# A change to a kernel

A Trainium2 kernel in raw Bass. Each change is traced through the code before it is run; then its result is given, and at the end why.

## The inputs

From the reference program:

~~~python
D_MODEL = 1024
BATCH = 1
SEQ = 128
DEPTH = 1
DEC_BATCH = 1
DEC_SEQ = 512
PAST_LEN = 128
GRID_W = 64
HEAD_DIM = 64
N_Q_HEADS = 8
N_KV_HEADS = 2
GQA_GROUP = N_Q_HEADS // N_KV_HEADS
D_ATTN = N_Q_HEADS * HEAD_DIM
D_KV = N_KV_HEADS * HEAD_DIM
RWKV_HEAD = 64
N_RWKV_HEADS = 8
D_RWKV = N_RWKV_HEADS * RWKV_HEAD
DECAY_LORA = 32
AAA_LORA = 32
GATE_LORA = 96
D_RWKV_IN = 3 * D_RWKV + 2 * DECAY_LORA + 2 * AAA_LORA + GATE_LORA
D_IN = D_ATTN + 2 * D_KV + D_RWKV_IN
D_MIX = D_ATTN + D_RWKV
RWKV_SPLITS = [D_RWKV, 2 * D_RWKV, 3 * D_RWKV, 3 * D_RWKV + 2 * DECAY_LORA, 3 * D_RWKV + 2 * DECAY_LORA + 2 * AAA_LORA]
N_GROUPS = 4
EXPERTS_PER_GROUP = 4
N_EXPERTS = N_GROUPS * EXPERTS_PER_GROUP
TOP_K_FINE = 2
D_EXPERT = 512
Q_BLOCK = 128
ROPE_THETA = 10000.0
NORM_EPS = 1e-6
GN_EPS = 64e-5
DECAY_SCALE = 0.6065306597
kernel_name = 'hymba_gqa_rwkv7_hmoe_diffusion_step'
~~~

The reference program's inputs, by name, type and shape:

~~~text
x_prompt: float32 [1, 128, 1024]
x_sample: float32 [1, 512, 1024]
cache_k: float32 [1, 1, 128, 2, 64]
cache_v: float32 [1, 1, 128, 2, 64]
state_rwkv: float32 [1, 1, 2, 8, 64, 64]
c: float32 [1, 1024]
c_ctx: float32 [1024]
w_mod: float32 [1, 1024, 6144]
b_mod: float32 [1, 6144]
norm1_g: float32 [1, 1024]
norm2_g: float32 [1, 1024]
w_in: float32 [1, 1024, 2528]
mu_shift: float32 [1, 2, 1760]
q_norm_g: float32 [1, 64]
k_norm_g: float32 [1, 64]
w0: float32 [1, 2, 512]
w_lora_up: float32 [1, 2, 32, 512]
a0: float32 [1, 2, 512]
a_lora_up: float32 [1, 2, 32, 512]
g_lora_up: float32 [1, 96, 512]
k_k: float32 [1, 512]
k_a: float32 [1, 512]
r_k: float32 [1, 8, 64]
ln_x_g: float32 [1, 512]
ln_x_b: float32 [1, 512]
w_out: float32 [1, 1024, 1024]
router_c: float32 [1, 1024, 4]
router_c_b: float32 [1, 4]
router_f: float32 [1, 1024, 16]
router_f_b: float32 [1, 16]
exp_gate: float32 [1, 16, 1024, 512]
exp_up: float32 [1, 16, 1024, 512]
exp_down: float32 [1, 16, 512, 1024]
~~~

## The kernel

This version passes the check below. Parts that the changes do not touch are left out, as marked.

~~~python
from contextlib import ExitStack
import numpy as np
import concourse.bass as bass
from concourse import mybir
F32 = mybir.dt.float32
I32 = mybir.dt.int32
ACT = mybir.ActivationFunctionType
ALU = mybir.AluOpType
AX = mybir.AxisListType
P = 128
D = 1024
KT = D // P
T_CTX, T_LAT = 128, 512
T = T_CTX + T_LAT
NTT = T // P
# ... lines 16 to 19 left out
D_QKV = D_ATTN + 2 * D_KV
PAST = 128
D_RWKV = 512
NC4 = D_RWKV // P
LORA_IN = 128
GATE_LORA = 96
NET = 14
C = 64
NCH = T // C
DS = 0.6065306597
NG, EPG, NE = 4, 4, 16
# ... lines 31 to 43 left out
_CONST = {}
# ... lines 45 to 113 left out
        self.eng, self.sem, self.n = eng, sem, 0
# ... lines 115 to 118 left out
def build(nc, x_prompt, x_sample, cache_k, cache_v, state_rwkv, c, c_ctx, w_mod, b_mod, norm1_g, norm2_g, w_in,
# ... lines 120 to 123 left out
    with ctx:
        phase_sems = []
        def sem(name):
            one = nc.alloc_semaphore(name)
            phase_sems.append(one)
            return one
        top = [0]
        arena = ctx.enter_context(nc.sbuf_tensor("arena", [P, 53000], F32))
        ps = ctx.enter_context(nc.psum_tensor("ps", [P, 8, 512], F32))
        def view(at, *shape):
            n = int(np.prod(shape))
            assert at + n <= 53000, (at, n)
            v = arena[:, at:at + n]
            if len(shape) == 1:
                return v
            names = "abcdef"[:len(shape)]
            return v.rearrange("p (%s) -> p %s" % (" ".join(names), " ".join(names)), **dict(zip(names, shape)))
# ... lines 141 to 155 left out
        mask_s = view(_CONST["bsel"][0], 2, 2, 2 * C)
# ... lines 157 to 164 left out
        LORA_AT = top[0]
# ... lines 166 to 183 left out
        CB = top[0]
# ... lines 185 to 187 left out
        R = CB + NET * T + NTT * D_QKV
# ... lines 189 to 211 left out
        z_set, z_done = sem("ztile_set"), nc.alloc_semaphore("zero_done")
# ... lines 213 to 218 left out
        E_ORDER = [12, 13] + list(range(4, 12)) + list(range(4))
# ... lines 220 to 314 left out
        def width_of(e):
            return P if e < NET - 1 else GATE_LORA
        CHM = R + 4 * T + T + PAST
        chm = view(CHM, 2, NCH, NC4, 4, C)
        at = CHM + 8 * NC4 * T
        sigT = view(at, 2, NTT, D_RWKV)
        prob_c, probT_c = view(at, 2, 4, P), view(at + 8 * P, 2, 4, P); at += 2 * NTT * D_RWKV
# ... lines 322 to 324 left out
        negmax, rsum, rinv = view(at, 40), view(at + 40, 40), view(at + 80, 40); at += 120
# ... lines 326 to 328 left out
        prob = view(LORA_AT, 2, 640)
        A_, R_, B_, K_ = range(4)
        def side_of(z, j):
# ... lines 332 to 337 stand in the diff
             "rk_ok", "bo_mm", "bo_ok", "kkb_mm", "kk_ok", "sigw_ok", "al_mm", "siga_ok", "kf_ok", "cs_mm", "exps_ok", "bk_ok", "a_ok", "ops_done", "st_bo"))
        (xs_mm, cmax_ok, cexp_ok, cnorm_ok, ct_mm, ct_ok, cpv_mm, s_mm, max_ok, exp_ok, inv_ok, pt_mm, pt_ok, pv_mm, ev_ok, at_ok,
         dve2) = (sem(n) for n in (
             "ctx_s_mm", "ctx_max_ok", "ctx_exp_ok", "ctx_norm_ok", "ctx_turn_mm", "ctx_turn_ok", "ctx_pv_mm", "s_mm", "max_ok",
             "exp_ok", "inv_ok", "pt_mm", "pt_ok", "pv_mm", "ev_ok", "at_ok", "dve2"))
        st_aT, st_last = [sem("st_attn0"), sem("st_attn1")], nc.alloc_semaphore("st_attn_last")
# ... lines 344 to 370 left out
        NHEAD = 2 * NC4
        def chunk_at(z, s):
            f, n = (0, N_CTX) if s < N_CTX else (N_CTX, NCH - N_CTX)
            i = s - f
            return f + i if z == 0 else f + n - 1 - i
        def rows(v, p):
            return v[64 * p:64 * p + 64]
# ... lines 378 to 393 left out
        def diag_out(act, to, banks, e0):
            return act.activation(to.rearrange("q c (p m) -> q p m c", p=2)[:, :, 4 * e0:4 * e0 + 8, :],
                                  ps[:, banks, 0:256].rearrange("q p (m c) -> q p m c", m=8), ACT.Copy, scale=-1.0)
        def solve(dve, ch, lo, hi):
            O = diagonal(Of)
            for i in range(lo, hi):
                pr = prod[:, :, 0:i, 0:i]
                column = Msf.rearrange("p (b x) -> p b x", b=2)[:, :, i:32 * i:32]
                ch(dve.tensor_tensor(pr, column.unsqueeze(2).to_broadcast([P, 2, i, i]),
                                     O[:, :, 0:i, 0:i].rearrange("p b j c -> p b c j"), ALU.mult))
                ch(dve.tensor_reduce(O[:, :, i, 0:i], pr, AX.X, ALU.add))
        MX0, MS0, OF0, PROD0 = (CB + n for n in (0, 1024, 2080, 3136))
# ... lines 406 to 412 stand in the diff
        def weighted_keys(dve, c4):
# ... lines 414 to 419 stand in the diff
                for tt in range(NTT):
                    src_x = x_prompt[0] if tt == 0 else x_sample[0, (tt - 1) * P:tt * P, :]
                    sp.dma_start(xs[:, tt, :], src_x).then_inc(ld_x[tt], 16)
                for n, (what, slot) in enumerate(order1):
                    src, w = chunk_of(what)
                    if held_by[what]:
                        kind, j = held_by[what]
                        if kind == "mod":
                            sp.wait_ge(modrow_mm, j + 1)
                        elif kind == "qkv":
                            sp.wait_ge(qkv_mm, 2 * NTT)
                        elif kind == "rw":
                            sp.wait_ge(rw_mm, 2 + 4 * RW_ORDER.index(j))
                        else:
                            sp.wait_ge(mod2_mm, j + 1)
                    sp.dma_start(ring_of(what)[:, :, 0:w], src).then_inc(ld_ring[slot], 16)
                    if n == 7:
                        sp.dma_start(const[:, EARLY_CONST:], consts[:, EARLY_CONST:NCONST]).then_inc(ld_const2, 16)
                        sp.wait_ge(z_set, 1)
                    for e in ZERO_BEHIND.get(n, ()):
                        zero_region(sp, e, ztile)
                sp.wait_ge(kv_ok, NTT)
                sp.wait_ge(qn_ok, 1)
                sp.dma_start(new_cache_v[0, 0].rearrange("s h d -> s (h d)"), vv[:, 0, :]).then_inc(st_cv, 16)
                sp.dma_start(new_cache_k[0, 0].rearrange("s h d -> s (h d)"), qn[:, 0, 512:640]).then_inc(kc_out, 16)
                for g in range(2):
                    sp.wait_ge(row_ok, g + 1)
                    for cc in range(2):
                        sp.dma_start(mod_d[cc, 2048 * g:2048 * (g + 1)].rearrange("(j n) -> j n", n=512),
                                     mrow2[4 * cc:4 * cc + 4, g, :]).then_inc(st_row[g], 16)
                sp.wait_ge(st_cv, 16)
                sp.wait_ge(kc_out, 16)
            @block.gpsimd
            def _(pool):
                pool.memset(cond32, 0.0).then_inc(cond_zero, 1)
                pool.memset(shift_c, 0.0).then_inc(shift_zero, 1)
                pool.memset(raw, 0.0).then_inc(raw_zero, 1)
                pool.memset(ztile, 0.0).then_inc(z_set, 1)
                pool.wait_ge(col_mm, 1)
                for dst, src in small_mu:
                    pool.dma_start(dst, src, allow_slow_non_contiguous=True).then_inc(ld_mu, 16)
                pool.wait_ge(shifted_k, 1)
                for dst, src in small:
                    pool.dma_start(dst, src, allow_slow_non_contiguous=True).then_inc(ld_small, 16)
                for z in range(2):
                    pool.dma_start(lora_w[64 * z:64 * z + 32, :], w_lora_up[0, z]).then_inc(ld_small, 16)
                    pool.dma_start(lora_w[64 * z + 32:64 * z + 33, :], w0[0, z].unsqueeze(0)).then_inc(ld_small, 16)
                    for g in range(2):
                        pool.dma_start(lora_a[64 * g + 32 * z:64 * g + 32 * z + 32, :], a_lora_up[0, z]).then_inc(ld_small, 16)
                for g in range(2):
                    for cc in range(2):
                        pool.dma_start(brow2[4 * cc:4 * cc + 4, g, :], b_mod[0, 2048 * (1 + g):2048 * (2 + g)].rearrange(
                            "(j n) -> j n", n=512)).then_inc(ld_brow[g], 16)
                pool.wait_ge(hT_mm, NTT)
                pool.memset(g2row[0:8, :], 1.0).then_inc(g2_ones, 1)
                pool.wait_ge(g2_ones, 1)
                for cc in range(2):
                    pool.dma_start(g2row[4 * cc:4 * cc + 2, :], norm2_g[0].rearrange("(j n) -> j n", n=512)).then_inc(ld_g2, 16)
            @block.scalar
            def _(act):
# ... lines 480 to 484 left out
                def mod_copy(j):
# ... lines 486 to 488 left out
                    act.activation(modrow[:, j % 2, :], ps[:, 4 + j, :], ACT.Copy).then_inc(mod_cp, 1)
# ... lines 490 to 495 left out
                def h_turned(tt):
                    act.wait_ge(hT_mm, tt + 1)
                    b = 2 * (tt % 2)
                    act.activation(hT[:, :, tt * P:(tt + 1) * P],
                                   ps[:, b:b + 2, :].rearrange("p b (k t) -> p (b k) t", t=P), ACT.Copy).then_inc(hT_ok, 1)
                def q_out(tt):
                    act.wait_ge(qkv_mm, 2 * tt + 1)
                    act.activation(qk[:, tt, 0:512], ps[:, 4 + 2 * (tt % 2), :], ACT.Copy).then_inc(q_ok, 1)
                def low_out(n):
                    m, e = width_of(E_ORDER[n]), E_ORDER[n]
                    act.wait_ge(rw_mm, n + 1)
                    for cc, (raw_at, t0, bank, w) in enumerate(((1, 0, 2 + n, T_CTX), (130, T_CTX, n, T_LAT))):
                        act.activation(raw[0:m, n, raw_at:raw_at + w], ps[0:m, bank, 0:w], ACT.Identity, bias=low_c[0:m, n, cc:cc + 1])
                        ins = act.activation(rws[0:m, e, t0:t0 + w], ps[0:m, bank, 0:w], ACT.Identity, bias=low_m[0:m, n, cc:cc + 1],
                                             scale=mu_c0[0:m, e:e + 1])
                    ins.then_inc(raw_ok, 1)
# ... lines 512 to 583 left out
            def _(dve):
# ... lines 585 to 627 left out
                def low_shift():
                    dve.wait_ge(lowc_mm, 1)
                    for i, m in enumerate((LORA_IN, GATE_LORA)):
                        ch(dve.tensor_copy(low_c[0:m, i], ps[0:m, 3, T_CTX + 2 * i:T_CTX + 2 * i + 2]))
                        ins = dve.tensor_scalar(low_m[0:m, i], low_c[0:m, i], mu_c0[0:m, E_ORDER[i]:E_ORDER[i] + 1], None, ALU.mult)
# ... lines 633 to 635 left out
                def mixed(n):
# ... lines 637 to 640 left out
                    for k, off in ((0, 0), (1, 2)):
                        for (a, b), base in (((0, T_CTX), 0), ((T_CTX, T), T_CTX + 1)):
                            ins = dve.scalar_tensor_tensor(o[:, a:b], r_[:, base + off:base + off + b - a],
# ... lines 644 to 688 left out
                def turned_heads(tt):
# ... lines 690 to 708 left out
                    for k in range(4):
                        ins = dve.tensor_tensor(o4[:, :, k, :], x4[:, :, k ^ 1, :],
# ... lines 711 to 745 left out
            def _(pe):
# ... lines 747 to 848 left out
                def beside_last(k):
                    if k == 3:
                        reduce_rows(1)
                        pe.wait_ge(raw_ok, NET - 1)
# ... lines 853 to 898 left out
            @block.sync
            def _(sp):
                sp.wait_ge(z_again, 1)
                for e in ZERO_LATE:
                    zero_region(sp, e, zrow)
                sp.dma_start(xg_d[SPARE_ROW:, :].rearrange("p (h n) -> p h n", n=512), zrow.unsqueeze(1).to_broadcast([P, 2, 512])).then_inc(z_done, 16)
                sp.dma_start(yg_d[STORED * P:, :].rearrange("(p b) (h n) -> p (b h) n", p=P, n=512),
                             zrow.unsqueeze(1).to_broadcast([P, 4, 512])).then_inc(z_done, 16)
                sp.wait_ge(z_done, 16 * (NE + 2))
            @block.gpsimd
            def _(pool):
                for u in range(2):
                    pool.wait_ge(st_row[u], 32)
                pool.memset(zrow, 0.0).then_inc(z_again, 1)
# ... lines 913 to 918 stand in the diff
                    pe.wait_ge(rk_ok, c4 + 1)
                    if c4:
                        pe.wait_ge(bo_ok, c4)
                    else:
                        pe.wait_ge(raw_ok, NET)
# ... lines 924 to 956 left out
                def scores(i):
                    L, j = PAIRS2[i]
                    if i:
                        pe.wait_ge(exp_ok, 2 * i)
# ... lines 961 to 977 left out
                def turn(i, g):
                    n = 2 * i + g
                    pe.wait_ge(exp_ok, n + 1)
# ... lines 981 to 993 left out
                def values(i):
                    L, j = PAIRS2[i]
                    pe.wait_ge(pt_ok, 2 * i + 2)
                    if i:
                        pe.wait_ge(ev_ok, i)
# ... lines 999 to 1002 left out
                    mm.then_inc(pv_mm, 1)
# ... lines 1004 to 1026 left out
                for i in range(NP2):
# ... lines 1028 to 1031 left out
                    if i == NP2 - 1:
                        pe.wait_ge(ops_done, 2 * NC4)
                        pe.wait_ge(exp_ok, 2 * NP2)
                        for n in range(4):
                            diag_blocks(pe, n, (n - n % 2, n - n % 2 + 1), n % 2).then_inc(first_mm, 1)
                    if i < NP2 - 2:
                        running_sums(1 + i // 2, i % 2)
                    else:
# ... lines 1040 to 1045 stand in the diff
                    for j in range(4):
                        mm = pe.transpose(ps[:, 4 + g, j * P:(j + 1) * P], prob_c[:, g, j], ident)
                mm.then_inc(ct_mm, 1)
# ... lines 1049 to 1054 left out
            @block.scalar
            def _(act):
# ... lines 1057 to 1064 left out
                def key_factors(c4):
                    act.wait_ge(siga_ok, 2 * c4 + 2)
                    for z in range(2):
                        act.activation(part(z, K_, c4), part(z, B_, c4), ACT.Identity, bias=ka1v[:, c4:c4 + 1],
                                       scale=kav[:, c4:c4 + 1]).then_inc(kf_ok, 1)
                def exps(n, p):
# ... lines 1071 to 1079 left out
                    act.activation(by_chunk(t_ei[n % 2])[:, lo:hi], sums, ACT.Exp, scale=DS).then_inc(exps_ok, 1)
                def ctx_exps(g):
                    act.wait_ge(cmax_ok, g + 1)
                    for j in range(4):
                        m = 32 + 4 * g + j
                        act.activation(prob_c[:, g, j], ps[:, 7, j * P:(j + 1) * P], ACT.Exp, bias=negmax[:, m:m + 1],
                                       accum_out=rsum[:, m:m + 1]).then_inc(cexp_ok, 1)
                def exponent(i, g):
# ... lines 1088 to 1091 left out
                    act.activation(prob[:, g], score_banks(g), ACT.Exp, bias=negmax[:, n:n + 1],
                                   accum_out=rsum[:, n:n + 1]).then_inc(exp_ok, 1)
                def turned(i, g):
                    n = 2 * i + g
                    act.wait_ge(pt_mm, n + 1)
                    if i >= 2:
                        act.wait_ge(pv_mm, i - 1)
                    tiles = 6 if divisors_with(i, g) >= 0 else 5
                    act.activation(probT[:, i % 2, g, 0:tiles].rearrange("p y t -> p (y t)"), whole(4, tiles * P), ACT.Copy).then_inc(pt_ok, 1)
# ... lines 1101 to 1108 left out
                act.wait_ge(z_done, 16 * ZERO_LATE[0])
# ... lines 1110 to 1114 left out
                for i in range(NP2):
# ... lines 1116 to 1127 left out
                    if i in (5, 9, 13):
                        act.wait_ge(ev_ok, i - 1)
                        attn_store(i // 4, i // 4 - 1)
                for n in range(0, 4, 2):
# ... lines 1132 to 1137 stand in the diff
                attn_store(NLAT, NLAT - 1)
                act.wait_ge(cpv_mm, 1)
                act.wait_ge(st_aT[0], 32)
                act.activation(attnT[0], ps[:, 7, :].rearrange("p (j t) -> p j t", t=P), ACT.Copy).then_inc(at_ok, 1)
# ... lines 1142 to 1146 left out
            @block.vector
            def _(dve):
# ... lines 1149 to 1155 left out
                def unit_keys(c4):
# ... lines 1157 to 1159 left out
                    dve.scalar_tensor_tensor(part(0, A_, c4), by_chunk(rws[:, 4 + c4, :]), kkv[:, c4:c4 + 1], by_chunk(whole(0)), ALU.mult, ALU.mult).then_inc(kk_ok, 1)
# ... lines 1161 to 1197 left out
                def inverted(i):
                    dve.wait_ge(exp_ok, 2 * i + 2)
                    dve.reciprocal(rinv[:, 2 * i:2 * i + 2], rsum[:, 2 * i:2 * i + 2]).then_inc(inv_ok, 1)
                def divided(i):
# ... lines 1202 to 1204 left out
                    dve.wait_ge(pv_mm, i + 1)
                    dve.wait_ge(pt_ok, min(2 * i + 3, 2 * NP2))
                    dve.tensor_tensor(attnT[L % 2][:, j], ps[:, PV, j * P:(j + 1) * P], divisors(i), ALU.mult).then_inc(ev_ok, 1)
                dve.wait_ge(shift_ok, NET)
# ... lines 1209 to 1230 left out
                ch(dve.memset(Of, 0.0))
                ch(dve.tensor_copy(diagonal(Of), cst("eye16", 16, 16).unsqueeze(1).to_broadcast([P, 2, 16, 16])))
                ctx_maximum(1)
# ... lines 1234 to 1279 stand in the diff
            "diag_mm", "diag_ok", "diag_turned", "solved", "w4_mm", "z4_ok", "xt_mm", "xt_ok"))
        zeroed, u_zero, ld_state, st_state, so_mm, si_mm, so_ok, si_ok, dve4 = (sem(n) for n in (
            "zeroed", "u_zero", "ld_state", "st_state", "state_out_mm", "state_in_mm", "state_out_ok", "state_in_ok",
# ... lines 1283 to 1285 left out
        def last_step(z, c_):
            return [s for s in range(STEPS) if chunk_at(z, s) == c_][0]
        def steps_until(z, lo, hi):
            return 1 + max(last_step(z, c_) for c_ in range(lo, hi))
        def visited(z, s):
            return last_step(1 - z, chunk_at(z, s)) < s
        def state_in(s):
            return states[s % 2]
        def state_out(s):
            return states[2 if s == 1 else (s + 1) % 2]
        def at_block(z, b, j):
            return 64 * side_of(z, j) + 32 * b
        def block32(v, z, b, j):
            q = at_block(z, b, j)
# ... lines 1300 to 1307 stand in the diff
            return chunk_at(z, s) % 2
        GROUPS = ((0, 1, 2, 3), (4, 5, 6, 7), (8, 9))
        FIRST = (0, 1)
        FOUR_QUADRANTS = [(p * NC4 + 2 * jj + jh, z, 2 * jj + jh) for jj in range(2) for p in range(2) for jh in range(2) for z in range(2)]
        CHUNK = 4 * NC4 * C
        wout = view(CHM, 2, KT, 512)
        shift2, gate1, gain2 = (view(CHM + n * CHUNK, 2, D) for n in (8, NCH, NCH + 2))
        attnX, bonus2 = view(CHM + (NCH + 4) * CHUNK, NC4, T), view(CHM + (NCH + 7) * CHUNK, NC4, T)
        ld_wout = [sem("ld_wout0"), sem("ld_wout1")]
        ld_at, ld_bo, ld_g1 = sem("ld_attn"), sem("ld_bonus"), sem("ld_gate1")
# ... lines 1318 to 1331 left out
        with nc.Block() as block:
            @block.sync
            def _(sp):
                assert steps_until(1, 0, 2) <= 2 and steps_until(0, 0, 4) <= 4
                assert steps_until(1, 7, NCH) <= 6 and steps_until(1, 4, 7) <= 8
                for s in range(2, STEPS):
                    sp.wait_ge(y_mm, s)
                    if s in (4, 5):
                        sp.wait_ge(rhs_mm, s + 1)
                        wout_piece(sp, 4 * (s - 4))
                    for k, done in enumerate((d1_mm, l5_mm, d2_mm)):
                        if s in (3, 7, 9) and k:
                            continue
                        sp.wait_ge(done, s + 1)
                        if s in (2, 3):
                            n = k if s == 2 else 3
                            half = slice(512 * (n % 2), 512 * (n % 2) + 512)
                            sp.dma_start(gate1[:, n // 2, half], mod_d[n // 2, half].partition_broadcast(P)).then_inc(ld_g1, 16)
                        elif s in (4, 5):
                            wout_piece(sp, 4 * (s - 4) + 1 + k)
                        else:
                            a4 = k if s in (6, 8) else 3
                            if s == 8 and k == 0:
                                sp.wait_ge(st_last, 32)
                            to, src, got = (bonus2, bonus_d, ld_bo) if s < 8 else (attnX, attn_d, ld_at)
                            sp.dma_start(to[:, a4], src[:, a4 * T:(a4 + 1) * T]).then_inc(got, 16)
                    if s == 3:
                        sp.wait_ge(so_ok, 1)
                        for z in range(2):
                            for p in range(2):
                                sp.dma_start(new_state[0, 0, z].rearrange("(j p) v k -> p v j k", p=2)[p], rows(stage_out[:, z], p)).then_inc(st_state, 16)
                sp.wait_ge(st_state, 64)
            @block.gpsimd
            def _(pool):
# ... lines 1366 to 1371 stand in the diff
                    for w in range(2):
                        for jh in range(2):
                            c_ = chunk_at(w ^ jh, s)
                            heads = rows(vt, c_ % 2)[:, c_ // 2].rearrange("q p j n -> q (p j) n")
                            pool.tensor_copy(rows(u, 1 - w)[:, w, jh::2], heads[:, jh::2]).then_inc(ld_v[s % 2], 1)
                            pool.wait_ge(ld_v[s % 2], 4 * (s // 2) + 2 * w + jh + 1)
                    for w in range(2):
                        if s or w:
                            pool.wait_ge(u_zero, 2 * s + w)
                        pool.memset(rows(u, w)[:, w], 0.0).then_inc(u_zero, 1)
                    if s == 0:
                        pool.wait_ge(u_zero, 2)
                        pool.memset(states[0], 0.0).then_inc(zeroed, 1)
# ... lines 1385 to 1396 stand in the diff
                            mm = pe.transpose(ps[:, BSN + z, j * P:(j + 1) * P], both(chm, z, s, j, B_), ident)
                        mm.then_inc(t_mm[z], 1)
                def inner(s):
                    g, e = s // 4, s % 4
                    pe.wait_ge(g_ok[0], s + 1)
                    pe.wait_ge(g_ok[1], s + 1)
                    pe.wait_ge(solved, g + 1)
                    for p in range(2):
                        for j in range(NC4):
                            h = p * NC4 + j
                            for z in range(2):
                                X = (T1 if z == 0 else T2)[g % 2]
                                for b in range(2):
                                    q = at_block(z, b, j)
                                    mm = pe.matmul(ps[q:q + 32, BINNER, h * 32:(h + 1) * 32],
                                                   block32(G[s % 2], z, b, j)[:, z, h, 32 * b:32 * b + 32],
# ... lines 1413 to 1428 left out
                def right_sides(s):
                    S, u = state_in(s), UV[s % 2]
                    for z in range(2):
                        pe.wait_ge(g_ok[z], s + 1)
                        if s == 2:
                            pe.wait_ge(si_ok, 2)
                        elif s:
                            pe.wait_ge(s_ok[z], s)
# ... lines 1437 to 1466 left out
                def new_states(s):
                    for w in range(2):
                        pe.wait_ge(u_ok[w], s + 1)
                    for z in range(2):
                        pe.wait_ge(kb_ok[z], s + 2)
# ... lines 1472 to 1476 left out
                        mm.then_inc(sn_mm[z], 1)
                def outputs(s):
                    S, u = state_in(s), UV[s % 2]
                    for z in range(2):
                        pe.wait_ge(u_ok[z], s + 1)
                        if s:
                            pe.wait_ge(y_ok[z], s)
                    for j in range(NC4):
                        if s:
                            for z in range(2):
                                pe.matmul(rows(ps, token_half(z, s))[:, BY, j * P:(j + 1) * P], channels(R_, z, s, j), S[:, z, j],
                                          start=True, stop=False)
                        for p in range(2):
                            for z in range(2):
                                h = 2 * j + p
                                mm = pe.matmul(rows(ps, token_half(z, s))[:, BY, h * C:(h + 1) * C], G[s % 2][:, z, p * NC4 + j, C:],
                                               u[:, side_of(z, j), p * NC4 + j], start=(s == 0), stop=(s == 0 or p == 1))
                    mm.then_inc(y_mm, 1)
                def turned_states(bank, part_of, done):
                    for z in range(2):
                        for j in range(NC4):
                            for p in range(2):
# ... lines 1499 to 1506 stand in the diff
                pe.wait_ge(g_ok[0], 1)
                diag_blocks(pe, 4, (BDIAG, BDIAG + 1), 0).then_inc(m_mm, 1)
                diag_blocks(pe, 5, (BDIAG, BDIAG + 1), 1).then_inc(m_mm, 1)
                for z in range(2):
                    pe.wait_ge(kb_ok[z], 1)
# ... lines 1512 to 1516 left out
                for s in range(STEPS):
                    more = s + 1 < STEPS
                    right_sides(s)
                    if more:
                        if s == 0:
                            pe.wait_ge(m_ok, 1)
                        if s == 2:
# ... lines 1524 to 1535 stand in the diff
                            pe.wait_ge(m_ok, 2)
                        if s:
                            for z in range(2):
                                pe.wait_ge(s_ok[z], s)
                        turn_kb(s + 1)
                    if s == 1:
                        pe.wait_ge(g_ok[0], s + 2)
                        for e in range(2):
                            diag_blocks(pe, 8 + e, (BDIAG, BDIAG + 1), e).then_inc(m_mm, 1)
                    if s == 2:
                        pe.wait_ge(g_ok[0], s + 2)
                        turned_states(BDIAG, lambda z, j, p: rows(states[2], p)[:, z, j, 64 * p:64 * p + 64], so_mm)
                    pe.wait_ge(rd_ok, s + 1)
                    by_inverse(s, 1, RHc, d2_mm)
# ... lines 1550 to 1558 left out
            def _(act):
                def later_diag_out(banks, first):
                    act.wait_ge(m_mm, first - 2)
                    diag_out(act, Mxs[first // 4], banks, first % 4).then_inc(m_ok, 1)
                def kb_out(s):
                    for z in range(2):
                        act.wait_ge(t_mm[z], s + 1)
                        act.activation(KB[s % 2][:, z].rearrange("q j n -> q (j n)"), ps[:, BSN + z, :], ACT.Copy).then_inc(kb_ok[z], 1)
                def inverse_out(s):
                    act.wait_ge(xt_mm, s + 1)
                    act.activation(XTf[s % 2].rearrange("q h n -> q (h n)"), ps[:, BINV, 0:256], ACT.Copy, scale=-1.0).then_inc(xt_ok, 1)
                def all_heads(v):
                    return v.rearrange("q h n -> q (h n)")
                for z in range(2):
                    for p in range(2):
                        act.dma_start(rows(stage_in[:, z], p), state_rwkv[0, 0, z].rearrange("(j p) v k -> p v j k", p=2)[p]).then_inc(ld_state, 16)
# ... lines 1575 to 1578 left out
                for s in range(STEPS):
                    more = s + 1 < STEPS
                    act.wait_ge(rhs_mm, s + 1)
                    act.activation(all_heads(RHc), ps[:, BRHS, :], ACT.Copy).then_inc(rh_ok, 1)
                    act.wait_ge(d1_mm, s + 1)
                    act.activation(all_heads(U1), ps[:, BRHS, :], ACT.Copy).then_inc(u1_ok, 1)
# ... lines 1585 to 1588 left out
                    if s == 2:
                        act.wait_ge(so_mm, 1)
                        act.activation(stage_out.rearrange("p z j n -> p (z j n)"), ps[:, BDIAG, :], ACT.Copy).then_inc(so_ok, 1)
                    act.wait_ge(d2_mm, s + 1)
                    act.activation(all_heads(rows(UV[s % 2], 0)[:, 0]), rows(ps, 0)[:, BRHS, :], ACT.Copy).then_inc(u_ok[0], 1)
                    if s == 2:
                        act.wait_ge(ms_ok, 1)
                    for z in range(2):
                        if not visited(z, s):
                            q = token_half(z, s)
                            act.wait_ge(y_mm, s + 1)
                            act.activation(all_heads(rows(ytok, q)[:, chunk_at(z, s) // 2]), rows(ps, q)[:, BY, :], ACT.Copy).then_inc(y_ok[z], 1)
                    if more:
                        inverse_out(s + 1)
            @block.vector
            def _(dve):
                ch = Chain(dve, dve4)
                def turn_diag(g):
                    dve.wait_ge(m_ok, 2 * g - (0 if len(GROUPS[g]) == 4 else 1))
                    ch(dve.transpose(Msf[:, 0:1024], Mxs[g].rearrange("p c m -> p (c m)")))
                    dve.nop().then_inc(ms_ok, 1)
                def turn_back(g, half):
# ... lines 1611 to 1613 left out
                        dve.wait_ge(xt_mm, 4 * (g - 1))
                    flat = Of[:, 0:1024]
                    if half == 0:
# ... lines 1617 to 1637 stand in the diff
                    ch(dve.tensor_scalar(pcm[:, :, :, :, p].rearrange("q z j c -> q (z j c)"), pc_all.rearrange("q z j c -> q (z j c)"),
                                         blockones[:, 64 * p:64 * p + 1], None, ALU.mult))
                dve.wait_ge(si_mm, 1)
                dve.wait_ge(zeroed, 1)
                for p in range(2):
                    dve.tensor_copy(rows(states[0], p).rearrange("q z j n -> q (z j) n")[:, :, 64 * p:64 * p + 64],
                                    rows(ps, p)[:, BRHS, :].rearrange("q (h n) -> q h n", n=C)).then_inc(si_ok, 1)
                z_out(0)
                for s in range(STEPS):
                    more = s + 1 < STEPS
                    g, at = 1 + s // 4, s % 4
                    if s < 8:
                        if at == 0:
                            turn_diag(g)
                        solve(dve, ch, *((1, 5), (7, 11), (12, 14), (15, 16))[at])
# ... lines 1653 to 1660 stand in the diff
                        if at < 3:
                            solve(dve, ch, *((5, 7), (11, 12), (14, 15))[at])
                        else:
                            turn_back(g, 1)
                    dve.wait_ge(d2_mm, s + 1)
                    dve.tensor_copy(rows(UV[s % 2], 1)[:, 1], rows(ps, 1)[:, BRHS, :].rearrange("q (h n) -> q h n", n=C)).then_inc(u_ok[1], 1)
                    if more:
                        z_out(s + 1)
                        for z in range(2):
                            S0, S1 = state_in(s)[:, z], state_out(s)[:, z]
                            sn = ps[:, BSN + z, :].rearrange("q (j n) -> q j n", j=NC4)
                            pc_ = pcm[:, z, :, chunk_at(z, s), :].unsqueeze(3).to_broadcast([P, NC4, 2, C])
                            dve.wait_ge(sn_mm[z], s + 1)
                            if s:
                                dve.tensor_tensor(S1, S0, sn, ALU.add).then_inc(s_add[z], 1)
                                dve.wait_ge(s_add[z], s)
                                dve.tensor_tensor(by_head(S1), by_head(S1), pc_, ALU.mult).then_inc(s_ok[z], 1)
                            else:
                                dve.tensor_tensor(by_head(S1), by_head(sn), pc_, ALU.mult).then_inc(s_ok[z], 1)
                    for z in range(2):
                        if visited(z, s):
# ... lines 1682 to 1684 left out
                            dve.wait_ge(y_ok[1 - z], last_step(1 - z, chunk_at(z, s)) + 1)
                            dve.tensor_tensor(ya, ya, rows(ps, q)[:, BY, :].rearrange("q (h n) -> q h n", n=C), ALU.add).then_inc(y_ok[z], 1)
# ... lines 1687 to 1745 left out
        prod = small_view(NTT, NE)
# ... lines 1747 to 1778 left out
        with nc.Block() as block:
            @block.sync
            def _(sp):
                load_wout(sp, 1)
                for tt in range(NTT):
                    src_x = x_prompt[0] if tt == 0 else x_sample[0, (tt - 1) * P:tt * P, :]
                    sp.dma_start(xs2[:, tt, :], src_x).then_inc(ld_x5, 16)
                for a, i in enumerate((2, 1)):
                    for cc in range(2):
                        sp.dma_start(mod_cols[:, a, cc, :], mod_d[cc, D * i:D * (i + 1)].rearrange("(k p) -> p k", p=P),
                                     allow_slow_non_contiguous=True).then_inc(ld_cols, 16)
                for i, dst, done in ((2, gain2, ld_m2), (1, shift2, ld_m2), (3, gate2, ld_g2b)):
                    for cc in range(2):
                        sp.dma_start(dst[:, cc, :], mod_d[cc, D * i:D * (i + 1)].partition_broadcast(P)).then_inc(done, 16)
                sp.dma_start(wu[0], exp_up[0, FIXED[0]].rearrange("(p k) n -> p k n", p=P)).then_inc(ld_u[0], 16)
                sp.wait_ge(cat_ok, NTT)
                sp.dma_start(wg[0], exp_gate[0, FIXED[0]].rearrange("(p k) n -> p k n", p=P)).then_inc(ld_g[0], 16)
                sp.dma_start(wd[0], exp_down[0, FIXED[0]].rearrange("(p k) n -> p k n", p=P)).then_inc(ld_d[0], 16)
                sp.wait_ge(mix_mm, 2 * NTT - 1)
                sp.dma_start(wg[1], exp_gate[0, FIXED[1]].rearrange("(p k) n -> p k n", p=P)).then_inc(ld_g[1], 16)
                sp.wait_ge(mix_mm, 2 * NTT)
                sp.dma_start(wu[1], exp_up[0, FIXED[1]].rearrange("(p k) n -> p k n", p=P)).then_inc(ld_u[1], 16)
                sp.wait_ge(ld_g2b, 32)
            @block.gpsimd
            def _(pool):
                for b, (t0, t1) in enumerate(BATCHES):
                    pool.wait_ge(slot_ok, b + 1)
                    for tt in range(t0, t1):
                        for r in range(2):
                            pool.indirect_dma_start(
                                out=xg_d, out_offset=bass.IndirectOffsetOnAxis(ap=slot_i[:, r * NTT + tt:r * NTT + tt + 1], axis=0),
                                in_=h2[tt], in_offset=None).then_inc(scattered[b], 16)
            @block.scalar
            def _(act):
# ... lines 1813 to 1823 left out
                for c4 in range(NC4):
                    ins = act.activation(bonus2[:, c4, :], bonus2[:, c4, :], ACT.Identity, bias=lnbv[:, c4:c4 + 1])
# ... lines 1826 to 2003 left out
            def _(dve):
# ... lines 2005 to 2036 left out
                def routing_weights():
                    dve.wait_ge(ld_cols, 64)
                    for cc in range(2):
                        ins = dve.tensor_tensor(shift_w[:, cc], router, mod_cols[:, 1, cc].unsqueeze(2).to_broadcast([P, KT, NG + NE]), ALU.mult)
                    ins.then_inc(rw_ok, 1)
                    for cc in range(2):
                        ins = dve.tensor_tensor(route_w[:, cc], router, mod_cols[:, 0, cc].unsqueeze(2).to_broadcast([P, KT, NG + NE]), ALU.mult)
                    ins.then_inc(rw_ok, 1)
                def base_row():
                    dve.wait_ge(base_mm, 1)
                    both = ps[:, 1, 160:160 + 2 * KT * (NG + NE)].rearrange("p (c k n) -> p c n k", c=2, k=KT)
                    for cc in range(2):
                        ins = dve.tensor_reduce(base[:, cc], both[:, cc], AX.X, ALU.add)
                    ch(ins)
                    ch(dve.tensor_tensor(base, base, rbias.unsqueeze(1).to_broadcast([P, 2, NG + NE]), ALU.add))
                def residual(tt, halves=(0, 1)):
# ... lines 2053 to 2057 left out
                    for half in halves:
# ... lines 2059 to 2061 left out
                        ins = dve.tensor_tensor(xs2[:, tt, cols], xs2[:, tt, cols], h2[tt][:, cols], ALU.add)
# ... lines 2063 to 2087 left out
                def choose(b, t0, t1):
                    n, ts = t1 - t0, slice(t0, t1)
                    dve.wait_ge(lg_mm, 2 * t1)
                    for tt in range(t0, t1):
                        ins = dve.scalar_tensor_tensor(logits[:, tt], ps[:, (0, 0, 1, 1, 0)[tt], tt * 32:tt * 32 + NG + NE], rstd[:, tt:tt + 1],
# ... lines 2093 to 2105 left out
                    for r, hot in ((0, hot1), (1, hot2)):
                        ins = dve.tensor_tensor(E12[:, r, ts].rearrange("p t (g e) -> p t g e", g=NG),
# ... lines 2108 to 2277 left out
            def _(pool):
                pool.wait_ge(early_ok, 1)
                pool.wait_ge(y_st, 16 * STORED)
                for tt in (1, 2, 3, 0, 4):
                    for r, dst in enumerate((yA, yB)):
                        pool.indirect_dma_start(
                            out=dst[tt], out_offset=None, in_=yg_d,
                            in_offset=bass.IndirectOffsetOnAxis(ap=back_i[:, r * NTT + tt:r * NTT + tt + 1], axis=0)).then_inc(got[tt], 16)
# ... lines 2286 to 2651 left out
def kernel(**inputs):
# ... lines 2653 to 2658 left out
    for name in _INS + ['consts']:
        a = const_table() if name == 'consts' else _np.ascontiguousarray(inputs[name])
        arrays[f"in_{name}_dram"] = a
        args.append(nc.dram_tensor(f"in_{name}_dram", a.shape, _mybir.dt.from_np(a.dtype), kind="ExternalInput").ap())
    for i, (shape, dtype) in enumerate(_OUTS):
        dt = _mybir.dt.from_np(_np.dtype(dtype))
        args.append(nc.dram_tensor(f"out_{i}_dram", shape, dt, kind="ExternalOutput").ap())
# ... lines 2666 to 2668 left out
~~~

## The check

Each version is built for the chip and then run in the instruction-level simulator with its race detector on. The run must end, and the outputs must be finite and agree with the reference within bounds. A version can fail by a data race, a semaphore race, a deadlock, NaN or inf, wrong values, a read of memory that it has not written, or a refusal by the build. The simulator fills memory that was never written with NaN and refuses most reads of bytes that still belong to an earlier tile.

## Change 1, to the kernel above

~~~diff
--- before.py
+++ after.py
@@ -332,6 +332,7 @@
             return z ^ (j % 2)
         def place_of(z, k, j):
             return 5 - k if side_of(z, j) and k >= B_ else k
+        first_sems = list(phase_sems)
         z_again = sem("zrow_set")
         (rk_ok, bo_mm, bo_ok, kkb_mm, kk_ok, sigw_ok,
          al_mm, siga_ok, kf_ok, cs_mm, exps_ok, bk_ok, a_ok, ops_done, st_bo) = (sem(n) for n in (
@@ -406,7 +407,7 @@
         SOLVE_END = CB + 3648
         assert SOLVE_END <= CB + 8 * T
         Mx, Msf, Of, prod = view(MX0, 32, 32), view(MS0, 2 * 528), view(OF0, 2 * 528), view(PROD0, 2, 16, 16)
-        EARLY = 13
+        cinv_ok = sem("ctx_inv_ok")
         first_mm, first_out, ld_mask = sem("first_diag_mm"), sem("first_diag_ok"), sem("ld_mask")
         ROUND = ((0, 1, 2), (3, 4))
         PV = 6
@@ -414,6 +415,45 @@
             if c4 >= 2:
                 dve.wait_ge(bo_mm, c4 - 1)
             dve.scalar_tensor_tensor(t_rk[c4 % 2], rws[:, c4, :], rkv[:, c4:c4 + 1], rws[:, 4 + c4, :], ALU.mult, ALU.mult).then_inc(rk_ok, 1)
+        YACC = CHM + 8 * NC4 * T
+        yacc = view(YACC, NCH, NC4, C)
+        ytok = view(YACC, NTT, NHEAD, C)
+        zones = [[SOLVE_END, CB + 12 * T], [CB + NET * T + NCH * NC4 * C, R], [R, CHM],
+                 [YACC + NCH * NC4 * C, 53000], [LORA_AT, LORA_AT + 4 * D_RWKV]]
+        def place_tile(*shape):
+            n = int(np.prod(shape))
+            for zone in zones:
+                if zone[0] + n <= zone[1]:
+                    zone[0] += n
+                    return view(zone[0] - n, *shape)
+            raise AssertionError((n, zones))
+        G = [place_tile(2, 2 * NC4, 2 * C) for _ in range(2)]
+        KB = [place_tile(2, NC4, P) for _ in range(2)]
+        UV = [place_tile(2, NHEAD, C) for _ in range(2)]
+        Mxs = [Mx, view(YACC + 3 * NHEAD * C, 32, 32), Mx]
+        T1, T2 = [place_tile(32, 32) for _ in range(2)], [place_tile(32, 32) for _ in range(2)]
+        states = [place_tile(2, NC4, P) for _ in range(2)]
+        states.append(T2[1].rearrange("q a b -> q (a b)").rearrange("q (z j n) -> q z j n", z=2, j=NC4))
+        stage_in = T1[1].rearrange("q a b -> q (a b)")[:, 0:2 * NC4 * C].rearrange("q (z j n) -> q z j n", z=2, j=NC4)
+        RHc, U1 = place_tile(NHEAD, C), place_tile(NHEAD, C)
+        stage_out = place_tile(2, NC4, C)
+        XTf = [place_tile(NHEAD, 32) for _ in range(2)]
+        Zc = place_tile(NHEAD, 32)
+        pcm = place_tile(2, NC4, NCH, 2)
+        def both(v, z, s, j, first):
+            return v[:, z, chunk_at(z, s), j, first:first + 2, :].rearrange("q k n -> q (k n)")
+        g_mm, g_ok = [[nc.alloc_semaphore(f"{n}_{d}") for d in ("fwd", "bwd")] for n in ("gram_mm", "gram_ok")]
+        def gram(pe, s, z):
+            for j in range(NC4):
+                for p in range(2):
+                    mm = pe.matmul(ps[:, 2 * z + p, j * P:(j + 1) * P], both(rows(chm, p), z, s, j, B_), both(rows(chm, p), z, s, j, A_),
+                                   start=True, stop=True)
+            mm.then_inc(g_mm[z], 1)
+        def masked(dve, s, z):
+            dve.wait_ge(g_mm[z], s + 1)
+            dve.tensor_tensor(G[s % 2][:, z].rearrange("q (i y) n -> q i (y n)", y=2),
+                              ps[:, 2 * z:2 * z + 2, :].rearrange("q b (x n) -> q (b x) n", x=2),
+                              mask_s[:, z].rearrange("q y n -> q (y n)").unsqueeze(1).to_broadcast([P, NC4, 4 * C]), ALU.mult).then_inc(g_ok[z], 1)
         with nc.Block() as block:
             @block.sync
             def _(sp):
@@ -913,6 +953,11 @@
                 pool.wait_ge(kkb_mm, NC4)
                 pool.dma_start(mask_s.rearrange("p z a n -> p (z a n)"), consts[:, NCONST:NCONST + 8 * C]).then_inc(ld_mask, 16)
                 pool.wait_ge(ld_mask, 16)
+                pool.wait_ge(pv_mm, 6)
+                pool.wait_ge(exp_ok, 12)
+                pool.wait_ge(ev_ok, 5)
+                pool.wait_ge(z_done, 16 * (NE + 2))
+                nc.clear_and_free_semaphores(first_sems)
             @block.tensor
             def _(pe):
                 def bonus_sums(c4):
@@ -1040,6 +1085,9 @@
                         ctx_scores(i - (NP2 - 2))
                     if i:
                         values(i - 1)
+                pe.wait_ge(first_out, 2)
+                gram(pe, 0, 0)
+                gram(pe, 0, 1)
                 pe.wait_ge(cnorm_ok, 1)
                 pe.wait_ge(pt_ok, 2 * NP2)
                 for g in range(2):
@@ -1132,6 +1180,12 @@
                     act.wait_ge(first_mm, n + 2)
                     diag_out(act, Mx, slice(n, n + 2), n).then_inc(first_out, 1)
                 ctx_exps(1)
+                act.wait_ge(cinv_ok, 1)
+                for g in range(2):
+                    for j in range(4):
+                        m = 32 + 4 * g + j
+                        ins = act.activation(prob_c[:, g, j], prob_c[:, g, j], ACT.Copy, scale=rinv[:, m:m + 1])
+                ins.then_inc(cnorm_ok, 1)
                 act.wait_ge(ct_mm, 1)
                 act.activation(probT_c.rearrange("p g j t -> p g (j t)"), ps[:, 4:6, :], ACT.Copy).then_inc(ct_ok, 1)
                 act.wait_ge(ev_ok, NP2)
@@ -1234,46 +1288,21 @@
                 dve.wait_ge(first_out, 2)
                 ch(dve.transpose(Msf[:, 0:1024], Mx.rearrange("p c m -> p (c m)")))
                 dve.wait_ge(cexp_ok, 8)
-                ch(dve.reciprocal(rinv[:, 32:40], rsum[:, 32:40]))
-                dve.tensor_tensor(prob_c.rearrange("p g j t -> p (g j) t"), prob_c.rearrange("p g j t -> p (g j) t"),
-                                  rinv[:, 32:40].unsqueeze(2).to_broadcast([P, 8, P]), ALU.mult).then_inc(cnorm_ok, 1)
+                dve.reciprocal(rinv[:, 32:40], rsum[:, 32:40]).then_inc(cinv_ok, 1)
                 divided(NP2 - 2)
-                solve(dve, ch, 1, 11)
+                solve(dve, ch, 1, 4)
+                dve.wait_ge(ld_mask, 16)
+                masked(dve, 0, 0)
+                solve(dve, ch, 4, 7)
+                masked(dve, 0, 1)
+                solve(dve, ch, 7, 11)
                 divided(NP2 - 1)
-                solve(dve, ch, 11, EARLY)
-        with nc.Block() as block:
-            @block.gpsimd
-            def _(pool):
-                nc.clear_and_free_semaphores(phase_sems)
-        YACC = CHM + 8 * NC4 * T
-        yacc = view(YACC, NCH, NC4, C)
-        ytok = view(YACC, NTT, NHEAD, C)
-        zones = [[SOLVE_END, CB + 12 * T], [CB + NET * T + NCH * NC4 * C, R], [R, CHM],
-                 [YACC + NCH * NC4 * C, 53000], [LORA_AT, LORA_AT + 4 * D_RWKV]]
-        def place_tile(*shape):
-            n = int(np.prod(shape))
-            for zone in zones:
-                if zone[0] + n <= zone[1]:
-                    zone[0] += n
-                    return view(zone[0] - n, *shape)
-            raise AssertionError((n, zones))
-        G = [place_tile(2, 2 * NC4, 2 * C) for _ in range(2)]
-        KB = [place_tile(2, NC4, P) for _ in range(2)]
-        UV = [place_tile(2, NHEAD, C) for _ in range(2)]
-        Mxs = [Mx, view(YACC + 3 * NHEAD * C, 32, 32), Mx]
-        T1, T2 = [place_tile(32, 32) for _ in range(2)], [place_tile(32, 32) for _ in range(2)]
-        states = [place_tile(2, NC4, P) for _ in range(2)]
-        states.append(T2[1].rearrange("q a b -> q (a b)").rearrange("q (z j n) -> q z j n", z=2, j=NC4))
-        stage_in = T1[1].rearrange("q a b -> q (a b)")[:, 0:2 * NC4 * C].rearrange("q (z j n) -> q z j n", z=2, j=NC4)
-        RHc, U1 = place_tile(NHEAD, C), place_tile(NHEAD, C)
-        stage_out = place_tile(2, NC4, C)
-        XTf = [place_tile(NHEAD, 32) for _ in range(2)]
-        Zc = place_tile(NHEAD, 32)
-        pcm = place_tile(2, NC4, NCH, 2)
+                solve(dve, ch, 11, 16)
+        second_sems = phase_sems[len(first_sems):]
         def sems(*names):
             return [[sem(f"{n}_{d}") for d in ("fwd", "bwd")] for n in names]
-        g_mm, g_ok, t_mm, kb_ok, u_ok, sn_mm, s_add, s_ok, y_ok = sems(
-            "gram_mm", "gram_ok", "turn_kb", "kb_ok", "u_ok", "sn_mm", "s_add", "s_ok", "y_ok")
+        t_mm, kb_ok, u_ok, sn_mm, s_add, s_ok, y_ok = sems(
+            "turn_kb", "kb_ok", "u_ok", "sn_mm", "s_add", "s_ok", "y_ok")
         rhs_mm, rh_ok, d1_mm, u1_ok, l5_mm, rd_ok, d2_mm, y_mm = (sem(n) for n in (
             "rhs_mm", "rh_ok", "first_mm", "u1_ok", "cross_mm", "rd_ok", "second_mm", "y_mm"))
         m_mm, m_ok, ms_ok, solved, w4_mm, z4_ok, xt_mm, xt_ok = (sem(n) for n in (
@@ -1300,8 +1329,6 @@
             return v[q:q + 32]
         def channels(k, z, s, j):
             return chm[:, z, chunk_at(z, s), j, place_of(z, k, j), :]
-        def both(v, z, s, j, first):
-            return v[:, z, chunk_at(z, s), j, first:first + 2, :].rearrange("q k n -> q (k n)")
         def pair_of(v, j):
             return v.rearrange("q (p j) n -> q p j n", p=2)[:, :, j, :]
         def token_half(z, s):
@@ -1366,6 +1393,11 @@
                 for s in range(STEPS):
                     if s >= 2:
                         pool.wait_ge(y_mm, s - 1)
+                    if s == 6:
+                        pool.wait_ge(xt_ok, 3)
+                        pool.wait_ge(solved, 1)
+                        pool.wait_ge(ld_g1, 16)
+                        nc.clear_and_free_semaphores(second_sems)
                     u = UV[s % 2]
                     if s:
                         pool.wait_ge(u_zero, 2 * s)
@@ -1385,12 +1417,6 @@
                         pool.wait_ge(zeroed, 1)
             @block.tensor
             def _(pe):
-                def gram(s, z):
-                    for j in range(NC4):
-                        for p in range(2):
-                            mm = pe.matmul(ps[:, 2 * z + p, j * P:(j + 1) * P], both(rows(chm, p), z, s, j, B_), both(rows(chm, p), z, s, j, A_),
-                                           start=True, stop=True)
-                    mm.then_inc(g_mm[z], 1)
                 def turn_kb(s):
                     for z in range(2):
                         for j in range(NC4):
@@ -1499,8 +1525,6 @@
                                 mm = pe.matmul(ps[64 * p:64 * p + 64, bank, (z * NC4 + j) * C:(z * NC4 + j + 1) * C],
                                                part_of(z, j, p), rows(istack, p), start=True, stop=True)
                     mm.then_inc(done, 1)
-                gram(0, 0)
-                gram(0, 1)
                 turn_kb(0)
                 pe.wait_ge(ld_state, 64)
                 turned_states(BRHS, lambda z, j, p: rows(stage_in, p)[:, z, j], si_mm)
@@ -1524,12 +1548,12 @@
                             pe.wait_ge(m_ok, 3)
                         if s == 3:
                             pe.wait_ge(so_ok, 1)
-                        gram(s + 1, 0)
+                        gram(pe, s + 1, 0)
                     pe.wait_ge(xt_ok, s + 1)
                     pe.wait_ge(rh_ok, s + 1)
                     by_inverse(s, 0, RHc, d1_mm)
                     if more:
-                        gram(s + 1, 1)
+                        gram(pe, s + 1, 1)
                     cross(s)
                     if more:
                         if s == 0:
@@ -1617,21 +1641,12 @@
                         ch(dve.transpose(T1[g % 2].rearrange("p c m -> p (c m)"), flat.rearrange("p (i j) -> p j i", i=32)))
                     else:
                         dve.transpose(T2[g % 2].rearrange("p c m -> p (c m)"), flat).then_inc(solved, 1)
-                def masked(s, z):
-                    dve.wait_ge(g_mm[z], s + 1)
-                    dve.tensor_tensor(G[s % 2][:, z].rearrange("q (i y) n -> q i (y n)", y=2),
-                                      ps[:, 2 * z:2 * z + 2, :].rearrange("q b (x n) -> q (b x) n", x=2),
-                                      mask_s[:, z].rearrange("q y n -> q (y n)").unsqueeze(1).to_broadcast([P, NC4, 4 * C]), ALU.mult).then_inc(g_ok[z], 1)
                 def z_out(s):
                     dve.wait_ge(w4_mm, s + 1)
                     dve.tensor_tensor(Zc, ps[:, BINNER, 0:256].rearrange("q (h n) -> q h n", n=32),
                                       eye32.unsqueeze(1).to_broadcast([P, NHEAD, 32]), ALU.add).then_inc(z4_ok, 1)
                 def by_head(v):
                     return v.rearrange("q j (p n) -> q j p n", p=2)
-                solve(dve, ch, EARLY, 14)
-                masked(0, 0)
-                solve(dve, ch, 14, 16)
-                masked(0, 1)
                 turn_back(0, 0)
                 turn_back(0, 1)
                 for p in range(2):
@@ -1653,8 +1668,8 @@
                         if at == 3:
                             turn_back(g, 0)
                     if more:
-                        masked(s + 1, 0)
-                        masked(s + 1, 1)
+                        masked(dve, s + 1, 0)
+                        masked(dve, s + 1, 1)
                     dve.wait_ge(l5_mm, s + 1)
                     dve.tensor_tensor(RHc, RHc, ps[:, BRHS, :].rearrange("q (h n) -> q h n", n=C), ALU.add).then_inc(rd_ok, 1)
                     if s < 8:
~~~

### Trace

1. Hunks in order.
- `first_sems = list(phase_sems)`: a build-time snapshot of the semaphores taken before `z_again`.
- `EARLY = 13` goes; `cinv_ok` is allocated.
- Placement of `G`, `KB`, `UV` and others, plus `both`, `gram`, `masked`, move above the second block. `g_mm` and `g_ok` now come from `nc.alloc_semaphore`.
- Pool, second block: four waits, then `clear_and_free_semaphores(first_sems)`.
- PE, second block: `wait_ge(first_out, 2)`, `gram(pe, 0, 0)`, `gram(pe, 0, 1)` into banks 0 to 3.
- Scalar: the context normalisation of `prob_c` in eight ACT.Copy, incrementing `cnorm_ok`.
- Vector: only the reciprocal remains, incrementing `cinv_ok`; `solve` runs 1..16 here, with two `masked` between. The clearing block goes; `second_sems` is the rest of the list.
- Third block: the pool clears `second_sems` at s == 6; `gram`, `masked` and the last solves leave it.

2. Is every name defined before use? `SOLVE_END` is set above; `NHEAD`, `chunk_at` and `rows` are printed before the hunk; `place_tile` comes before its callers. `zones` has the same five ranges and the calls have the same order, so each tile keeps its address and no total grows. Only `G[0]` is written earlier than before.

3. Semaphore snapshot. `cinv_ok`, `first_mm`, `first_out`, `ld_mask`, `z_again`, `ev_ok` and `st_aT` all come after the snapshot, so they fall in `second_sems`. The slice `phase_sems[len(first_sems):]` is taken before the third phase's `sem` calls, so no third-phase name is in it. `g_mm` and `g_ok` cross from the second block to the third: they are in neither list, so their count of 1 survives. `st_last` and `z_done` are also outside.

4. Does the first clear race with a wait? Waits on first-phase names printed in the second block: `pe.wait_ge(raw_ok, NET)` at c4 = 0, `dve.wait_ge(shift_ok, NET)`, and the pool's own `st_row`. The pool waits for `pv_mm` 6, which PE gives from `values(5)`; for `exp_ok` 12, from the scalar engine's sixth exponent pair; for `ev_ok` 5, from the vector engine. The `shift_ok` wait stands ahead of the vector engine's main work. `z_done` at 16*(NE+2) puts sync's issues behind. Whether `bonus_sums(0)` stands before `values(5)` is in left-out lines, though it opens the block's chain of operands. No printed wait falls after the clear.

5. Can these pool waits hang? `z_done` needs sync's late DMAs, which need `z_again`, which the same pool queue gave earlier with `pool.memset(zrow, 0.0).then_inc(z_again, 1)`. `pv_mm`, `exp_ok` and `ev_ok` come from engines that do not wait for the clear. No cycle.

6. PE's early gram. Bank use: `ps[:, 2 * z + p, ...]` gives 0, 1 for z = 0 and 2, 3 for z = 1. The previous writers there are the four `diag_blocks`: n = 0, 1 into banks 0, 1 and n = 2, 3 into banks 2, 3. Their reader is `diag_out(act, Mx, slice(n, n + 2), n)` for n = 0 and 2, giving `first_out` 1 and 2. The new wait for 2 therefore covers all four banks. Score reads ended with `exp_ok` 2*NP2, which PE waited for before the diagonal blocks. Context scores use bank 7, turns 4 and 5, values `PV` = 6: disjoint.
Are the `chm` operands written? PE waited `ops_done` 2*NC4 = 8 first. The statement that increments it is left out; by its count it closes both directions for all four column groups.

7. New order as a possible cycle: PE gram needs `first_out` 2 (scalar, after its loop). Vector already needed that same value before `cexp_ok` and PE's next wait `cnorm_ok`, so PE was behind it before. Scalar: `ctx_exps(1)`, then `cinv_ok`, given after `cexp_ok` 8, then `cnorm_ok`. Vector reaches the reciprocal before `divided(NP2 - 2)`, which needs `pv_mm` NP2-1 (PE's loop) and `pt_ok` 2*NP2-1. PE's `pt_ok` 2*NP2 wait stands after the loop, so the turns precede it. Vector's `masked` needs `g_mm` 1, given before PE's `cnorm_ok` wait. `divided(NP2 - 1)` follows both. Closed.

8. Scalar normalisation. `prob_c` in place, scale `rinv[:, m:m + 1]`, a [P,1] pointer in SBUF; the Trainium skill's ScalarE page lets scale be a per-partition pointer, and Copy is among its functions. The read of its own earlier exponentials is ordered through `cexp_ok` 8, the reciprocal and `cinv_ok`. `rinv[:, 32:40]` is complete because the increment rides on the reciprocal. The last of eight Copies carries `cnorm_ok`; the engine's queue is strict FIFO. m runs 32..35 and 36..39, matching `ctx_exps`. Values equal the old product.

9. Vector: is `G[0]` free when `masked` writes? `G[0]` begins at CB+3648 and spans 2048: z = 0 writes 3648..4671, z = 1 writes 4672..5695. `prod` ends at 3648, so the solve is not touched. These bytes are `rws` rows 5 to 8 (5*640 = 3200, 8*640 = 5120): keys and 576 columns of the first value row. Key reads precede `ops_done`. PE reads of row 8, if any, come before `gram` in PE's program order, and so before `g_mm`; scalar reads precede `first_out`. The bonus stage and its store are left out; whether a DMA reads row 8 late cannot be told from the printed lines. The mask is read only after `ld_mask` 16, which the vector engine now waits for itself.

10. Solve splits: 1..4, 4..7, 7..11, 11..16 cover 1..15 in sequence, each op through `ch`. `turn_back(0, 0)` later reads a finished `Of`.

11. Third block. PE waits `g_ok[0]` 1 before `diag_blocks(pe, 4...)`; `right_sides(0)` waits both `g_ok`. `gram(pe, 1, 0)` then overwrites banks 0, 1 after `g_ok` 1. `masked(dve, 1, z)` waits `g_mm` 2: the second gram. Last trip, s = 9: counts reach 10, as before.

12. Second clear, s == 6: `y_mm` 5, `xt_ok` 3, `solved` 1 and `ld_g1` 16 put PE, scalar, vector and sync inside the third block. Is `ld_g1` 16 ambiguous? Up to four DMAs raise it, three issued at s = 2, so increments of different DMAs can fill the 16; the DMA page warns of that for data. Here no data is taken: any increment shows that sync has issued its first `gate1` load, past all second-block waits, so the meaning holds. A strict detector could still object. All four waits are met by s = 3, so no hang.

13. Weighing: no certain fault found. The riskiest new access is `masked(dve, 0, 1)` over the value row, ordered by `pe.wait_ge(first_out, 2)` and `g_mm`; next come the `ld_g1` count and first-phase waits in unseen lines. The forecast is that the version passes, with a semaphore race as the likeliest alternative.

Verdict before the run: it passes the check (chance of passing: 68 in 100).

### Result

The version failed with a semaphore race.

~~~text
SemaphoreRace: Pool (I-3104) waits for semaphore $146 ld_gate1 >= 16, which can be met by SP (I-2958) (incremented it to 16) and also by SP (I-2965) (incremented it to 64): on hardware the wait may pass after either.
~~~

## Trying a fix

Step 12 raised this ambiguity: four `gate1` loads add 16 each to `ld_g1`, so $146 >= 16 may be met by I-2958 or I-2965. The wait needs their total, 64, which leaves no increment uncounted and still proves sync has entered the third block.

~~~diff
--- before.py
+++ after.py
@@ -1397,5 +1397,5 @@
                         pool.wait_ge(xt_ok, 3)
                         pool.wait_ge(solved, 1)
-                        pool.wait_ge(ld_g1, 16)
+                        pool.wait_ge(ld_g1, 64)
                         nc.clear_and_free_semaphores(second_sems)
                     u = UV[s % 2]
~~~

Sync issues loads n = 0, 1, 2 at s = 2 and n = 3 at s = 3, so 64 is reached without help from the pool's sixth trip, and no printed line raises it further. No space or other count changes. The remaining risk is a second fault behind this one: a second-block wait or a store's late increment in left-out lines, unordered against either early clear. A pass is the likelier end. Chance of passing: 80 in 100.

The patched version passed the check.

The run confirms that the four `gate1` loads were the ambiguity and that no second fault stood behind it in the check; the patched version was not run on a chip. The patch cures the fault: no increment of `ld_g1` is left uncounted. It gives up a little freedom, since the clear now also waits for all four loads to land. The fix text miscounts one thing: the pool's trip at s == 6 is its seventh, not its sixth.

## Why change 1 failed

The rule that decides the case is settled: an increment that a wait does not count is safe when it is ordered after the wait, or after the increments that the wait counted. With a target of 16, the other loads' increments are ordered after neither, because sync never waits for a load's completion between issues, and no issue waits for the pool's trip at s == 6. Before the change the clear stood in a block of its own, and the pool waited for none of these loads.

On a chip the old wait does no harm that the printed code shows (not run). The pool reads none of `gate1`; it needs only proof that sync has left the second block, whose `z_again` wait precedes every such issue on sync's queue. Any increment proves that, and `ld_g1` is allocated after `second_sems` is sliced, so it is not cleared.

The trace in hindsight. Step 12 went wrong in its conclusion. It asked the right question, "Is `ld_g1` 16 ambiguous?", and found that "increments of different DMAs can fill the 16". It then closed with "the meaning holds", and added "A strict detector could still object". It assumed that a wait harmless in purpose is also accepted, though the check runs with a race detector on and names a semaphore race among its failures. A target of 16 against a total of 64, with no completion wait between issues, settled it before the run. Step 13 then ranked a pass above a fault already derived.

Step 12 has a second slip: "All four waits are met by s = 3". `pool.wait_ge(y_mm, s - 1)` at s = 6 asks for 5, which `outputs(4)` gives. The absence of a hang still stands.

To carry over. When an added wait targets a semaphore that several DMAs raise with no completion wait between them, compare the target with the total: a part of the total can be met by different increments, and unless the uncounted ones are ordered after the wait, or after the increments that the wait counted, the detector refuses it even if no data depends on which one came.
